# A change to a kernel

A Trainium2 kernel in raw Bass. Each change is traced through the code before it is run; then its result is given, and at the end why.

## The inputs

From the reference program:

~~~python
D_MODEL = 1024
BATCH = 1
SEQ = 512
DEPTH = 1
PLE_DIM = 256
HEAD_DIM = 64
D_CONF = 3 * D_MODEL // 8
D_SHORT = 3 * D_MODEL // 8
D_POOL = D_MODEL - D_CONF - D_SHORT
D_IN = 2 * D_CONF + 3 * D_SHORT + D_POOL
IN_SPLITS = tuple(int(v) for v in np.cumsum([D_CONF, D_CONF, D_SHORT, D_SHORT, D_SHORT]))
CONF_KERNEL = 31
SHORT_KERNEL = 3
POOL_WINDOWS = (2, 4, 8, 16)
N_POOL_GROUPS = len(POOL_WINDOWS)
POOL_GROUP = D_POOL // N_POOL_GROUPS
N_EXPERTS = 32
TOP_K = 4
D_EXPERT = D_MODEL
SWIGLU_LIMIT = 7.0
SWIGLU_ALPHA = 1.702
MOE_BLOCK = 128
LN_EPS = 1e-5
DEEPNORM_ALPHA = float((2 * DEPTH) ** 0.25)
DEEPNORM_BETA = float((8 * DEPTH) ** -0.25)
ATTN_WIDTH = D_MODEL // 2
ATTN_HEADS = 8
ATTN_HEAD_DIM = ATTN_WIDTH // ATTN_HEADS
DILATED_PAIRS = ((128, 1), (512, 4), (2048, 16))
ATTN_BLOCK = 128
ROPE_THETA = 10000.0
HGRN_WIDTH = D_MODEL - ATTN_WIDTH
HGRN_EXPAND = 128
HGRN_HEADS = HGRN_WIDTH // HGRN_EXPAND
HGRN_CHUNK = 16
NORM_EPS = 1e-6
def setup_inputs(seed=0):
    out = dict(first_inputs(seed))
    for name, value in second_inputs(seed + 1).items():
        if name != "x":
            out[name + "_2"] = value
    return out
def setup_inputs(seed=0):
    import zlib
    import numpy as np
    out = dict(_drawn_inputs(seed))
    spreads = {}
    factors = {'conv_a_b': 2.698,
     'ln_a_b': 3.908,
     'router_b': 2.71,
     'b_gate_up': 7.932,
     'b_down': 5.238,
     'norm1_w_2': 4.296,
     'hgrn_norm_w_2': 6.846,
     'norm2_w_2': 13.47,
     'final_norm_w_2': 7.444}
    for name, (base, spread) in spreads.items():
        noise = np.random.default_rng([zlib.crc32(name.encode()), seed]).standard_normal(out[name].shape)
        drawn = base * np.exp(spread * noise) if base else spread * noise
        out[name] = __import__('jax').numpy.asarray(drawn.astype(out[name].dtype))
    for name, factor in factors.items():
        out[name] = (out[name] * factor).astype(out[name].dtype)
    return out
~~~

## The kernel

This version passes the check below. Parts that the changes do not touch are left out, as marked.

~~~python
from contextlib import ExitStack
import numpy as np
import concourse.bass as bass
from concourse import mybir
ALU = mybir.AluOpType
ACT = mybir.ActivationFunctionType
AX = mybir.AxisListType
F32 = mybir.dt.float32
F32R = mybir.dt.float32r
I32 = mybir.dt.int32
U32 = mybir.dt.uint32
P = 128
S = 512
D = 1024
KT = D // P
TT = S // P
# ... lines 17 to 29 left out
TOP_GATE = float(LIMIT / (1.0 + np.exp(-SW_ALPHA * LIMIT)))
CAP = 96
BLOCKS = (S * TOPK + E * (CAP - 1)) // CAP
TABLE = BLOCKS + 4
LEAST_BLOCKS = -(-S * TOPK // CAP)
MAX_PER_EXPERT = -(-S // CAP)
META = 64
NB_META = 57
META_T = META - 1
META_LAST = META - 2
CHUNKS = 2
ROUNDS = 3
GU_PIECES = 8
PIECES = 12
# ... lines 44 to 49 stand in the diff
HEADS = 8
DH = 64
SCALE = DH ** -0.5
HG_HEADS = 4
LEVELS = 9
AHEAD = 4
TILE_LEVELS = 7
VT_STEPS = [3 * KT, 3 * KT + 4, 4 * KT] + [4 * KT + (3 * n + 1) // 2 for n in range(1, 22)] + [8 * KT] * 9
VT_ORDER = [(g, k) for g in range(4) for k in range(KT)] \
    + [(g, k) for half in range(2) for g in (4, 5) for k in range(4 * half, 4 * half + 4)] \
    + [(g, k) for g in (6, 7) for k in range(KT)]
VT_DONE = [next(u for u in range(HEADS * TT) if VT_STEPS[u + 1] > VT_ORDER.index((g, KT - 1))) for g in range(3, 8)]
O_AT = [24, 26, 28, 30]
FFN = 2816
# ... lines 64 to 66 left out
CH = 4096
HW = CH // 2
# ... lines 69 to 76 left out
AT_ROW = [q * S - P * (q * (q - 1) // 2) for q in range(TT + 1)]
AT_HEAD = AT_ROW[TT]
FFN_HALVES = FFN_T + FFN_T // 2
FRAW = 3
FPAIRS = 3
# ... lines 82 to 101 left out
def build(nc, a):
    ctx = ExitStack()
    with ctx:
        def sb(name, shape, dt=F32):
            return ctx.enter_context(nc.sbuf_tensor(name, shape, dt))
        def sem(name):
            return ctx.enter_context(nc.semaphore(name))
        parts = [CH, CH, CH, CH, 2 * CH]
        with ExitStack() as alias:
            ring_r = [alias.enter_context(nc.sbuf_tensor(f"ring_r{n}", [P, w], F32R)) for n, w in enumerate(parts)]
# ... lines 112 to 126 left out
        bank = [ctx.enter_context(nc.psum_tensor(f"bank{i}", [P, 512], F32)) for i in range(8)]
        def v(at, n):
            return room[:, at:at + n]
        def vr(at, n):
            return room_r[:, at:at + n]
        def ring_at(at, n, of=None):
            q = min(at // CH, 4)
            return (ring if of is None else of)[q][:, at - q * CH:at - q * CH + n]
        def slot(n):
            return ring_at(n * CH, CH)
# ... lines 137 to 141 left out
        before = cst[:, 2 * P:3 * P]
        xT = v(0, KT * S).rearrange("p (k t) -> p k t", k=KT)
        x_hi = ring_at(5 * CH, KT * S, ring_r).rearrange("p (k t) -> p k t", k=KT)
        x_lo = ring_at(4 * CH, KT * S, ring_r).rearrange("p (k t) -> p k t", k=KT)
        zw_raw = [None, slot(1), slot(3), slot(0), ring_at(CH, KT * P)]
        zw_lo = [None, ring_at(CH, CH, ring_r), ring_at(3 * CH, CH, ring_r), ring_at(0, CH, ring_r), ring_at(CH, KT * P, ring_r)]
        zw_hi = [None, ring_at(2 * CH, CH, ring_r), vr(20480, CH), vr(0, CH), ring_at(CH + KT * P, KT * P, ring_r)]
# ... lines 149 to 153 left out
        ppad = v(15980, 2 * PP).rearrange("p (i t) -> p i t", i=2)
        invcnt = v(17036, 2 * S).rearrange("p (i t) -> p i t", i=2)
        pwin = v(18060, 2 * PP).rearrange("p (i t) -> p i t", i=2)
        mu_a = v(19116, S)
        rs_a = v(19628, S)
        AV, AG, CG, BV, BG, PL = [0, 2, 4], [1, 3, 5], [6, 8, 10], [7, 9, 11], [14, 15, 16], [12, 13]
        mixT = [z[:, j, :] for j in AV + BG + PL]
        SPLIT = [0, 1, 2, 6, 7]
        mixT_hi = {k: vr(n * S, S) for n, k in enumerate(SPLIT)}
        mixT_lo = {k: vr(4096 + (AV + BG + PL)[k] * S, S) for k in SPLIT}
        WO_ROWS = [slice(6 * 512, 8 * 512), slice(0, 3 * 512)]
        wo_raw = [slot(2), slot(3)]
        wo_hi = [ring_at(n * CH, CH, ring_r) for n in range(2)]
        wo_lo = [ring_at(n * CH, CH, ring_r) for n in (2, 3)]
# ... lines 168 to 173 stand in the diff
        bdn = v(11264, D)
        GT = v(9216, S)
        oh = v(9728, TT * TOPK * E).rearrange("p (i k e) -> p i k e", i=TT, k=TOPK)
        ohw = v(10240, TT * TOPK * E).rearrange("p (i k e) -> p i k e", i=TT, k=TOPK)
        mask = v(10752, TT * E).rearrange("p (i e) -> p i e", i=TT)
        gmat = v(10880, TT * E).rearrange("p (i e) -> p i e", i=TT)
        pos = v(11008, TT * E).rearrange("p (i e) -> p i e", i=TT)
        logit = v(11136, TT * E).rearrange("p (i e) -> p i e", i=TT)
        cmp_be = v(4096, NB_META * E)
        plet = v(6656, S)
        lgT = v(6016, S)
        braw = v(20480, 4 * 512)
        bias_tab = vr(12288, 4 * 512)
        sel_cur = vr(7680, P)
# ... lines 188 to 198 left out
        raw_w = [ring_at(n * HW, HW) for n in range(PIECES)]
        w_lo = [ring_at(n * HW, HW, ring_r) for n in range(PIECES)]
        w_hi = [vr(at, HW) for at in (20480, 22528, 14336, 9216)]
# ... lines 202 to 222 left out
        uT_lo = [ring_at(4 * CH + HG_HEADS * AT_HEAD + n * S, S, ring_r) for n in range(6)] \
            + [ring_at(3 * CH + n * S, S, ring_r) for n in (0, 7)]
# ... lines 225 to 235 left out
        AT = ring_at(4 * CH, HG_HEADS * AT_HEAD)
        c2 = slot(3)
# ... lines 238 to 245 left out
        mixed_hi = [vr(15616, S), ring_at(3 * CH + 7 * S, S, ring_r), None, None] + [vr(8192 + k * S, S) for k in range(HG_HEADS)]
        hg_lo, hg_hi = (vr(at, HG_HEADS * S).rearrange("p (h t) -> p h t", h=HG_HEADS) for at in (0, 8192))
        wo_rows = [slice(0, 2 * S), slice(4 * S, 8 * S)]
        wo2_raw = [slot(2), slot(1)]
        wo2_lo = [ring_at(n * CH, CH, ring_r) for n in (2, 1)]
# ... lines 251 to 258 left out
        un2 = ring_at(4 * CH, CH).rearrange("p (i d) -> p i d", i=TT)
        u2T_hi = vr(0, KT * S).rearrange("p (k t) -> p k t", k=KT)
        u2T_lo = vr(20480, KT * S).rearrange("p (k t) -> p k t", k=KT)
        p_hi = [ring_at(n * CH, HW, ring_r) for n in range(RING2)]
        p_raw = [ring_at(n * CH + HW, HW) for n in range(RING2)]
        p_lo = [ring_at(n * CH + HW, HW, ring_r) for n in range(RING2)]
        fraw_w = [ring_at(n * HW, HW) for n in (0, 1, 6)]
        fpair = [ring_at(n * CH, CH, ring_r) for n in (5, 1, 2)]
        f_hi = [q[:, 0:HW] for q in fpair]
        f_lo = [q[:, HW:CH] for q in fpair]
        kt_hi, kt_lo = (ring_at(at, 4 * S, ring_r).rearrange("p (k t) -> p k t", k=4) for at in (4 * CH, 4 * CH + HW))
# ... lines 270 to 275 left out
        names = """xT_in consts_in xtok_in start_in ln_rows_in late_in table_zeroed h_out scattered y_out z_ready z_evac
            pads_ready conv_ready sq_ready mean_ready var_ready std_ready ln_a_ready sgl_ready pool_in_ready
            pool_ready short_ready zhi_done zlo_done lgT_ready pool_out_ready mixT_ready mix_ready mix_evac v1_ready s1_ready hn_ready hT_done_a
            hT_done_v hnT_ready h_ready router_ready mask_ready pos_ready e_ready ex_ready meta_ready dest_ready
            gm_ready gT_ready GT_ready pleg_ready plep_ready ple_parts ple_evac bdn_ready bdn_done idx_in sum_begun
# ... lines 281 to 290 left out
        raw_in = [sem(f"raw_in{n}") for n in range(PIECES)]
# ... lines 292 to 297 left out
        def chunk_cols(n):
            return {4: KT * P, 9: 2 * D}.get(n, CH)
        def chunk(eng, n):
            q = PRE_SLOT[n]
            eng.wait_ge(chunk_in[q], 16 * PRE_SLOT[0:n + 1].count(q))
            return slot(q)
        def after(b, s):
            return b * PIECES + (s + 1)
# ... lines 306 to 310 left out
        def at_cols(h, q, t, n):
            if t == q * P:
                at = (h * TT + q) * P
            else:
                at = HG_HEADS * S + h * (AT_HEAD - S) + AT_ROW[q] - q * P + t - (q + 1) * P
            return AT[:, at:at + n]
# ... lines 317 to 319 left out
        def out_rows(eng, n):
            q = 2 - n
            eng.wait_ge(chunk_in[q], 16 * (PRE_SLOT.count(q) + len(range(q, HALVES, RING2)) + 1))
            return slot(q).rearrange("p (k c) -> p k c", k=KT)
# ... lines 324 to 331 left out
        def _(sp):
            x_rows = a["xT"].rearrange("p (k t) -> p k t", k=KT)
            sp.dma_start(xT[:, 0:2, :], x_rows[:, 0:2, :]).then_inc(s["start_in"], 16)
            sp.dma_start(slot(0)[:, 0:CH // 4], a["wd"][0, :, 0:CH // 4]).then_inc(s["start_in"], 16)
            sp.dma_start(xT[:, 2:KT, :], x_rows[:, 2:KT, :]).then_inc(s["xT_in"], 16)
            sp.dma_start(slot(0)[:, CH // 4:CH // 2], a["wd"][0, :, CH // 4:CH // 2]).then_inc(s["xT_in"], 16)
            sp.dma_start(slot(0)[:, CH // 2:CH], a["wd"][0, :, CH // 2:CH]).then_inc(chunk_in[0], 16)
            for n in range(1, PRE):
                if n == 2:
                    sp.wait_ge(s["consts_in"], 16 * 9)
                if n in pre_used:
                    sp.wait_ge(s[pre_used[n][0]], pre_used[n][1])
                sp.dma_start(slot(PRE_SLOT[n])[:, 0:chunk_cols(n)], a["wd"][n, :, 0:chunk_cols(n)])\
                  .then_inc(chunk_in[PRE_SLOT[n]], 16)
            sp.wait_ge(s["meta_ready"], 3)
            T = sp.value_load(meta[0:1, META_T:META_T + 1], min_val=LEAST_BLOCKS, max_val=BLOCKS)
# ... lines 348 to 360 stand in the diff
            sp.wait_ge(s["h_ready"], 2 * TT)
            sp.dma_start(rowvec[:, 0:D], a["rows"][2:3, :].broadcast_to([P, D])).then_inc(s["ln_rows_in"], 16)
            sp.dma_start(rowvec[:, D:2 * D], a["rows"][3:4, :].broadcast_to([P, D])).then_inc(s["ln_rows_in"], 16)
            def more_loads(b):
                with sp.If(b[0] < T):
                    block_loads(b[0], False)
                    if b[1:]:
                        more_loads(b[1:])
            with sp.Fori(1, BLOCKS, ROUNDS) as b:
                more_loads([b + q for q in range(ROUNDS)])
            for n in range(HALVES):
                if n < RING2:
                    sp.wait_ge(s["used"], last * PIECES + (PLACE[2 * n + 1] + 1))
                else:
# ... lines 375 to 380 left out
                if n == 2:
                    sp.wait_ge(s["used"], last * PIECES + (PLACE[7] + 1))
# ... lines 383 to 385 left out
            for n in range(2):
                sp.wait_ge(s["vt_ready"], 4 + 4 * n)
                sp.dma_start(slot(2 - n), a["wo"][n]).then_inc(chunk_in[2 - n], 16)
            for f in range(FFN_HALVES):
                if f == 0:
                    sp.wait_ge(s["vt_ready"], 8)
                elif f == 2:
                    sp.wait_ge(s["sc_done"], HEADS * TT)
                    sp.wait_ge(s["oT_ready"], TT)
                elif f >= FRAW:
# ... lines 396 to 403 left out
            for n in range(2):
                part = slice(n * 512, (n + 1) * 512)
                sp.wait_ge(s["out_ready"], TT + n)
                sp.dma_start(a["out"][(TT - 1) * P:TT * P, part], outt[:, TT - 1, part]).then_inc(s["out_written"], 16)
            sp.wait_ge(s["out_written"], 16 * (TT + 1))
        @block.gpsimd
        def _(pool):
# ... lines 411 to 463 left out
            def block_pool(b, first):
# ... lines 465 to 467 left out
                if not first:
# ... lines 469 to 474 left out
            for i in range(TT):
                if i == TT - 1:
                    pool.wait_ge(s["pleg_ready"], 2 * TT)
# ... lines 478 to 491 left out
        def _(act):
# ... lines 493 to 502 left out
            def z_hi(c):
                chunk(act, c)
                act.activation(zw_hi[c], zw_raw[c], ACT.Copy).then_inc(s["zhi_done"], 1)
            act.wait_ge(s["xT_in"], 32)
            act.activation(x_hi[:, 0:KT // 2, :], xT[:, 0:KT // 2, :], ACT.Copy).then_inc(s["zhi_done"], 1)
            act.activation(x_hi[:, KT // 2:KT, :], xT[:, KT // 2:KT, :], ACT.Copy).then_inc(s["zhi_done"], 1)
            z_hi(1)
            for j in range(17):
# ... lines 511 to 514 left out
                act.activation(dst, bank[j % 4][:, :], ACT.Sigmoid if j in AG else ACT.Copy).then_inc(s["z_evac"], 1)
# ... lines 516 to 521 left out
            for rows in WO_ROWS:
                for n in range(2):
                    chunk(act, 5 + n)
                    act.activation(wo_hi[n][:, rows], wo_raw[n][:, rows], ACT.Copy).then_inc(s["zhi_done"], 1)
            def mix_hi(k):
                act.activation(mixT_hi[k], mixT[k], ACT.Copy).then_inc(s["zhi_done"], 1)
# ... lines 528 to 532 left out
            for i in range(2):
                act.wait_ge(s["pool_out_ready"], i + 1)
                act.activation(z[:, PL[i], :], bank[6 + i][:, :], ACT.Copy, scale=pcol("pool_scale", i))\
# ... lines 536 to 542 left out
            for i in range(NC_T):
                act.wait_ge(s["mixT_ready"], i + 1)
                mix_hi(i)
            for i in range(TT):
                act.wait_ge(s["v1_ready"], i + 1)
                act.activation(rstd[:, i:i + 1], mva[:, i, 1:2], ACT.Sqrt, bias=eps_ln).then_inc(s["s1_ready"], 1)
            act.wait_ge(s["mix_ready"], 2 * TT)
            act.dma_start(pT, a["pT"].rearrange("p (k t) -> p k t", k=2)).then_inc(s["late_in"], 16)
            act.dma_start(bdn[0:E, :], a["bdn"]).then_inc(s["late_in"], 16)
            for k in range(0, KT, 2):
                act.wait_ge(s["hnT_ready"], k + 1)
                act.activation(hT[:, k, :], bank[k][:, :], ACT.Identity, bias=pcol("ln1_b", k), scale=pcol("ln1_g", k))\
                   .then_inc(s["hT_done_a"], 1)
            act.wait_ge(s["router_ready"], 1)
# ... lines 557 to 562 stand in the diff
                    act.wait_ge(s["used"], after(end, PIECES + s_ - 4))
                elif not first or s_ >= 8:
                    act.wait_ge(s["used"], after(b, s_ - 4))
                elif s_ == 0:
                    act.wait_ge(s["bias_split"], 1)
                elif s_ == 1:
                    act.wait_ge(s["ple_evac"], 2 * TT)
                elif s_ in (4, 5):
                    act.wait_ge(s["used"], s_ - 3)
                elif s_ == 6:
                    act.wait_ge(s["plep_ready"], 2 * TT)
                elif s_ == 7:
                    act.wait_ge(s["bdn_ready"], 2 * TT)
                act.activation(w_hi[s_ % PAIRS], raw_w[ORDER[s_]], ACT.Copy)\
                   .then_inc(s["hi_done"], counted(first or end is not None, s_))
            def ple_gate(g):
                act.wait_ge(s["pleg_ready"], g + 1)
# ... lines 580 to 583 left out
                act.activation(pproj[g % 4], bank[3 + g % 2][:, :], ACT.Copy).then_inc(s["ple_parts"], 1)
            act.wait_ge(s["h_ready"], 2 * TT)
            act.wait_ge(s["hnT_ready"], KT)
            def gathered_hi(b):
                act.wait_ge(s["xt_ready"], b + 1)
                for q in range(2):
                    ins = act.activation(xT_hi[:, 4 * q:4 * q + 4, 0:CAP],
                                         xt_bank(b, q)[:, 0:4 * CAP].rearrange("p (k s) -> p k s", k=4), ACT.Copy)
                ins.then_inc(s["x_hi"], 1)
            for g in range(2 * TT):
                if g == 2 * TT - 1:
                    act.wait_ge(s["pleg_ready"], 2 * TT)
# ... lines 596 to 599 left out
                if g == 2:
                    act.wait_ge(s["gT_ready"], 1)
                    act.activation(GT[0:E, :], bank[6][0:E, :], ACT.Copy).then_inc(s["GT_ready"], 1)
                if g == 1:
                    act.wait_ge(s["bias_one"], 1)
                    act.activation(bias_tab, braw, ACT.Copy).then_inc(s["bias_hi"], 1)
# ... lines 606 to 612 left out
            def turned_hi(b, c):
                act.wait_ge(s["turned"], b * CHUNKS + (c + 1))
                act.activation(actT_hi[:, 4 * c:4 * c + 4, 0:CAP],
                               bank[4 + c][:, 0:4 * CAP].rearrange("p (k s) -> p k s", k=4), ACT.Copy)\
                   .then_inc(s["act_hi"], 1)
            def outputs(b):
                act.wait_ge(s["used"], after(b + 1, 3))
                act.wait_ge(s["idx_kept"], b * 2 + 2)
                for n in range(2):
                    act.activation(y_sb[0:CAP, n * 512:(n + 1) * 512], bank[6 + n][0:CAP, :], ACT.Copy,
                                   scale=gate_cur[0:CAP, :]).then_inc(s["y_copied"], 1)
            def first_chunk(b, first=False):
                sigmoids(b, 0)
                split_hi(b, 9, first)
                split_hi(b, 10, first)
                turned_hi(b, 0)
                split_hi(b, 11, first)
# ... lines 630 to 633 left out
            def half_hi(h):
                half_in(act, h)
                act.activation(p_hi[h % RING2], p_raw[h % RING2], ACT.Copy).then_inc(s["fhi_done"], 1)
# ... lines 637 to 675 left out
            def normed(i):
                act.wait_ge(s["x2_ready"], X2_ROOT[i])
                act.activation(un[:, i, :], h2[:, i, :], ACT.Copy, scale=rstd[:, 4 + i:5 + i]).then_inc(s["un_ready"], 1)
# ... lines 679 to 688 left out
            for k in range(KT):
                act.wait_ge(s["unT_ready"], k + 1)
                act.activation(uT_hi[:, k, :], bank[k][:, :], ACT.Copy, scale=pcol("norm1", k)).then_inc(s["uT_done_a"], 1)
# ... lines 692 to 694 left out
            for j in range(20):
# ... lines 696 to 698 left out
                elif j < 8:
                    act.activation(hF[:, (j - 4) * S:(j - 3) * S], bank[j % 2][:, :], ACT.Sigmoid).then_inc(s["hsig_ready"], 1)
                elif j < 12:
                    act.activation(hG[:, j - 8, :], bank[j % 2][:, :], ACT.Sigmoid).then_inc(s["hsig_ready"], 1)
                else:
# ... lines 704 to 706 left out
                    act.activation(raw[:, m % 2, :], bank[j % 2][:, :], ACT.Copy).then_inc(s["p_evac"], 1)
# ... lines 708 to 713 left out
            def vt_out(g):
# ... lines 715 to 717 left out
                act.activation(v_tok[:, g, :] if g < 4 else i_tok[:, g - 4, :], bank[6 + g % 2][:, :], ACT.Copy)\
                   .then_inc(s["vt_evac"], 1)
            def probs_out(u):
# ... lines 721 to 724 left out
                act.activation(pTa[i], bank[2 + u % 2][:, 0:(i + 1) * P], ACT.Copy).then_inc(s["pt_evac"], 1)
            def head_out(h):
                act.wait_ge(s["pv_ready"], TT * (h + 1))
                lo = (h % 2) * DH
                act.activation(mix_att[lo:lo + DH, h // 2, :], bank[5][lo:lo + DH, :], ACT.Copy)\
                   .then_inc(s["pv_evac"], 1)
            def hgrn_evac(j):
# ... lines 732 to 734 left out
                act.activation(on[:, j, :], bank[6 + j % 2][:, :], ACT.Copy)
# ... lines 736 to 746 left out
            def wo_part_hi(q, n):
                out_rows(act, n)
                act.activation(wo2_hi[n][q], wo2_raw[n][:, wo_rows[q]], ACT.Copy).then_inc(s["fhi_done"], 1)
            def head_pair_hi(k):
                act.wait_ge(s["pv_evac"], 2 * k + 2)
                act.activation(mixed_hi[k], mixed[k], ACT.Copy).then_inc(s["fhi_done"], 1)
# ... lines 753 to 758 left out
            for u in range(HEADS * TT):
                h, i = divmod(u, TT)
# ... lines 761 to 775 left out
                elif u in WO_AT[2:4]:
# ... lines 777 to 784 left out
            for j in range(TT):
                act.wait_ge(s["hmix_ready"], j + 1)
                act.activation(hg_hi[:, :, j * P:(j + 1) * P], mix_hg[:, :, j * P:(j + 1) * P], ACT.Copy).then_inc(s["fhi_done"], 1)
            def ffn_hi(f):
# ... lines 789 to 791 left out
                elif f >= 1:
                    act.wait_ge(s["o2_ready"], 2 * TT)
                act.activation(f_hi[f % FPAIRS], fraw_w[f % FRAW], ACT.Copy).then_inc(s["fhi_done"], 1)
            def tile_hi(k):
# ... lines 796 to 798 left out
                act.activation(kt_hi[:, k % 4, :], fact[:, k, :], ACT.Copy).then_inc(s["kt_hi"], 1)
# ... lines 800 to 806 left out
            for k in range(KT):
                act.wait_ge(s["unT_ready"], KT + k + 1)
                act.activation(u2T_hi[:, k, :], bank[k][:, :], ACT.Copy, scale=pcol("norm2", k)).then_inc(s["u2T_hi"], 1)
# ... lines 810 to 840 left out
        def _(pe):
            def accumulate(out, pairs):
                n = len(pairs)
                for k, (lhsT, rhs) in enumerate(pairs):
                    ins = pe.matmul(out, lhsT, rhs, start=(k == 0), stop=(k == n - 1))
                return ins
            def product(out, x_hi, x_lo, w_hi, w_lo, start, stop):
                pe.matmul(out, x_hi, w_hi, start=start, stop=False, skip_group_check=True)
                pe.matmul(out, x_hi, w_lo, start=False, stop=False, skip_group_check=True)
                return pe.matmul(out, x_lo, w_hi, start=False, stop=stop, skip_group_check=True)
            pe.wait_ge(s["start_in"], 32)
            w0 = slot(0).rearrange("p (q k c) -> p q k c", q=2, k=KT)
# ... lines 853 to 862 left out
            chunk(pe, 0)
            for j in range(2, 4):
                first_tile(j, range(KT)).then_inc(s["z_ready"], 1)
            def z_tile(j):
                c = j // 4
                pe.wait_ge(s["zlo_done"], 2 + c)
                pe.wait_ge(s["z_evac"], j - 3)
                hi, lo = (w[c].rearrange("p (k c) -> p k c", k=KT) for w in (zw_hi, zw_lo))
                at = (j % 4) * P
                for k in range(KT):
                    ins = product(bank[j % 4][:, :], hi[:, k, at:at + P], lo[:, k, at:at + P], x_hi[:, k, :], x_lo[:, k, :],
                                  k == 0, k == KT - 1)
                ins.then_inc(s["z_ready"], 1)
            def mix(g, tiles):
                i, n = divmod(g, 2)
                w = chunk(pe, 5 + n).rearrange("p (k c) -> p k c", k=KT)
# ... lines 879 to 886 left out
            accumulate(bank[4][:, :], [(ones, z[:, t, :]) for t in AV]).then_inc(s["asum_ready"], 1)
# ... lines 888 to 893 left out
            accumulate(bank[5][:, :], [(ones, z[:, t, :]) for t in AG]).then_inc(s["var_ready"], 1)
            mix(4, range(NC_T, 2 * NC_T))
            for i in range(2):
                pe.wait_ge(s["pool_in_ready"], i + 1)
                accumulate(bank[6 + i][:, :], [(poolw[:, i, :], z[:, PL[i], :])]).then_inc(s["pool_out_ready"], 1)
            pe.wait_ge(s["std_ready"], 1)
            mix(5, range(NC_T, 2 * NC_T))
            def mix_split(g, tiles):
                i, n = divmod(g, 2)
                hi, lo = (w[n].rearrange("p (k c) -> p k c", k=KT) for w in (wo_hi, wo_lo))
                for k in tiles:
                    ins = product(bank[g][:, :], mixT_hi[k][:, i * P:(i + 1) * P], mixT_lo[k][:, i * P:(i + 1) * P],
                                  hi[:, k, :], lo[:, k, :], False, k == NC_T - 1)
# ... lines 907 to 909 left out
                mix(g, range(NC_T, 2 * NC_T))
            pe.wait_ge(s["zlo_done"], 10)
            for g in range(2 * TT):
                mix_split(g, range(2 * NC_T, KT))
            pe.wait_ge(s["zlo_done"], 15)
            for g in range(2 * TT):
                mix_split(g, range(NC_T)).then_inc(s["mix_ready"], 1)
            pe.wait_ge(s["mix_evac"], 2 * TT)
            for i in range(TT):
                pe.wait_ge(s["hn_ready"], i + 1)
                for k in range(KT):
                    ins = pe.transpose(bank[k][:, i * P:(i + 1) * P], hn[:, i, k * P:(k + 1) * P], ident)
                    if i == TT - 1:
                        ins.then_inc(s["hnT_ready"], 1)
            pe.wait_ge(s["hT_done_a"], KT // 2)
# ... lines 925 to 931 stand in the diff
                accumulate(bank[3 + g % 2][:, :],
# ... lines 933 to 944 stand in the diff
            pe.wait_ge(s["late_in"], 32)
            ple_proj(0)
            pe.wait_ge(s["lgT_ready"], 1)
            for i in range(TT):
                ins = pe.transpose(bank[7][:, i * E:(i + 1) * E], lgT[0:E, i * P:(i + 1) * P], ident[0:E, 0:E])
            ins.then_inc(s["router_ready"], 1)
            ple_gate(0)
            pe.wait_ge(s["mask_ready"], 1)
            for i in range(TT):
                accumulate(bank[5][:, i * E:(i + 1) * E],
                           [(ones, mask[:, j, :]) for j in range(i)] + [(before, mask[:, i, :])])
            accumulate(bank[5][:, TT * E:(TT + 1) * E], [(ones, mask[:, j, :]) for j in range(TT)])\
                .then_inc(s["pos_ready"], 1)
            ple(1)
            pe.wait_ge(s["gm_ready"], 1)
# ... lines 960 to 968 left out
            def bias_down(g):
                i, n = divmod(g, 2)
# ... lines 971 to 976 left out
                accumulate(bdn_bank(g)[:, :], [(GT[0:E, i * P:(i + 1) * P], bdn[0:E, n * 512:(n + 1) * 512])])\
# ... lines 978 to 1006 left out
            def gate_up(b, s_, first=False):
                i = ORDER[s_]
                c, at = divmod(i, 4)
                pe.wait_ge(s["lo_done"], after(b, s_))
                hi, lo = (w.rearrange("p (k h n) -> p k h n", k=2, h=2) for w in (w_hi[s_ % PAIRS], w_lo[i]))
                for q in range(2):
                    k = 2 * at + q
                    for h in range(2):
                        ins = product(bank[2 * c + h][:, :], xT_hi[:, k, :], xT_lo[:, k, :],
                                      hi[:, q, h, :], lo[:, q, h, :], False, k == KT - 1)
                        if k == KT - 1 and h == 0:
                            ins.then_inc(s["gate_done"], 1)
                ins.then_inc(s["used"], counted(first, s_))
            def down(b, s_, edge=False):
# ... lines 1021 to 1023 left out
                hi, lo = (w.rearrange("p (r c) -> p r c", r=2) for w in (w_hi[s_ % PAIRS], w_lo[i]))
                for r in range(2):
                    k = 2 * d + r
                    for n in range(2):
                        ins = product(bank[6 + n][:, :], actT_hi[:, k, :], actT_lo[:, k, :],
                                      hi[:, r, n * 512:(n + 1) * 512], lo[:, r, n * 512:(n + 1) * 512],
# ... lines 1030 to 1035 left out
            def block_pe(b, first):
# ... lines 1037 to 1039 left out
                gate_up(b, 0, first)
                gate_up(b, 1, first)
                if not first:
# ... lines 1043 to 1045 left out
                if first:
# ... lines 1047 to 1055 left out
                if not first:
# ... lines 1057 to 1101 left out
            def p_tile(j):
                pe.wait_ge(s["flo_done"], j // 2 + 1)
                hi, lo = (w[j // 2 % RING2].rearrange("p (k c) -> p k c", k=KT) for w in (p_hi, p_lo))
                if 2 <= j < 6:
                    pe.wait_ge(s["p_evac_v"], j - 1)
                elif 6 <= j < 10:
                    pe.wait_ge(s["hsig_ready"], j - 1)
                elif 10 <= j < 14:
                    pe.wait_ge(s["p_evac_v"], j - 5)
                elif j >= 14:
                    pe.wait_ge(s["p_evac"], j - 13)
                c = (j % 2) * P
                for k in range(KT):
                    if j == 0:
                        pe.wait_ge(s["uT_done_v"], k + 1)
                    ins = product(bank[j % 2][:, :], hi[:, k, c:c + P], lo[:, k, c:c + P], uT_hi[:, k, :], uT_lo[k],
                                  k == 0, k == KT - 1)
                ins.then_inc(s["p_ready"], 1)
            def level(n):
# ... lines 1121 to 1125 left out
                for h in range(HG_HEADS):
                    q0 = h * S
                    if n <= TILE_LEVELS:
                        for j in range(TT):
                            at = q0 + j * P
                            ins = pe.matmul(bank[2 + h][:, j * P:(j + 1) * P], hK[:, at:at + P], hQ[:, at:at + P],
                                            start=True, stop=True)
                    elif n == TILE_LEVELS + 1:
                        for j in range(2):
                            at = q0 + 2 * j * P
                            ins = pe.matmul(bank[2 + h][:, j * P:(j + 1) * P], hK[:, at:at + P],
                                            hQ[:, at + P:at + 2 * P], start=True, stop=True)
# ... lines 1138 to 1149 left out
            def vt_step(n):
# ... lines 1151 to 1153 left out
                hi, lo = (w[h % RING2].rearrange("p (k c) -> p k c", k=4)[:, k % 4, :] for w in (p_hi, p_lo))
# ... lines 1155 to 1157 left out
                ins = product(bank[6 + g % 2][:, :], uT_hi[:, k, i * P:(i + 1) * P], uT_lo[k][:, i * P:(i + 1) * P], hi, lo,
# ... lines 1159 to 1178 left out
            def scores(u):
                h, i = divmod(u, TT)
                lo = (h % 2) * DH
# ... lines 1182 to 1184 left out
                pe.matmul(bank[u % 2][:, 0:(i + 1) * P], qkT[lo:lo + DH, m, i * P:(i + 1) * P],
                          qkT[lo:lo + DH, 4 + m, 0:(i + 1) * P], start=True, stop=True).then_inc(s["sc_ready"], 1)
            def probs_T(u):
                h, i = divmod(u, TT)
# ... lines 1189 to 1194 left out
            def values(u):
                h, i = divmod(u, TT)
                lo = (h % 2) * DH
# ... lines 1198 to 1200 left out
                for j in range(i + 1):
                    ins = pe.matmul(bank[5][lo:lo + DH, i * P:(i + 1) * P], v_tok[:, j, h * DH:(h + 1) * DH],
                                    pTa[i][:, j * P:(j + 1) * P], start=(j == 0), stop=(j == i), skip_group_check=True)
                ins.then_inc(s["pv_ready"], 1)
            def w_out(g, first, last):
                i, n = divmod(g, 2)
                w = out_rows(pe, n)
                for k in range(first, last):
                    at = slice(i * P, (i + 1) * P)
                    if k in OUT_HI:
                        q, r = (0, k) if k < 4 else (1, k - 4)
                        pe.wait_ge(s["flo_done"], HALVES + (4 if k < 4 else WO_PARTS))
                        ins = product(bank[g][:, :], mixed_hi[k][:, at], mixed_lo[k][:, at], wo2_hi[n][q][:, r * S:(r + 1) * S],
                                      wo2_lo[n][:, k * S:(k + 1) * S], k == 0, k == KT - 1)
                    else:
                        ins = pe.matmul(bank[g][:, :], mixed[k][:, at], w[:, k, :], start=False, stop=False, skip_group_check=True)
# ... lines 1217 to 1262 left out
            for f in range(FFN_T):
# ... lines 1264 to 1266 left out
                hi, lo = (w[f % FPAIRS].rearrange("p (k c) -> p k c", k=KT) for w in (f_hi, f_lo))
                for n in range(2):
                    for k in range(KT):
                        if f == 0 and n == 0:
                            pe.wait_ge(s["u2T_lo"], k + 1)
                        ins = product(bank[2 * (f % 2) + n][:, :], hi[:, k, n * P:(n + 1) * P], lo[:, k, n * P:(n + 1) * P],
# ... lines 1273 to 1275 left out
            def ffn_down(c, i, n):
                f = FFN_T + c
                hi, lo = (w[f % FPAIRS].rearrange("p (r c) -> p r c", r=2) for w in (f_hi, f_lo))
                for r in range(2):
                    k = 2 * c + r
                    ins = product(bank[2 * i + n][:, :], kt_hi[:, k % 4, i * P:(i + 1) * P],
                                  kt_lo[:, k % 4, i * P:(i + 1) * P], hi[:, r, n * 512:(n + 1) * 512],
                                  lo[:, r, n * 512:(n + 1) * 512], k == 0, k == FFN_T - 1)
# ... lines 1284 to 1305 left out
        def _(dve):
            step = Steps(dve, s["dve_steps"])
            def z_lo(c):
                dve.wait_ge(s["zhi_done"], 2 + c)
                dve.tensor_tensor(zw_lo[c], zw_raw[c], zw_hi[c].bitcast(F32), ALU.subtract).then_inc(s["zlo_done"], 1)
            for q in range(2):
                half = slice(q * KT // 2, (q + 1) * KT // 2)
                dve.wait_ge(s["zhi_done"], q + 1)
                dve.tensor_tensor(x_lo[:, half, :], xT[:, half, :], x_hi[:, half, :].bitcast(F32), ALU.subtract)\
                   .then_inc(s["zlo_done"], 1)
            z_lo(1)
            def shifted_sum(out, buf, lo, shift, hi=P):
                return dve.tensor_tensor(out[lo:hi], buf[lo:hi, POOL_PAD:PP], buf[lo:hi, POOL_PAD - shift:PP - shift],
# ... lines 1319 to 1356 left out
            for i in range(NC_T):
                dve.tensor_tensor(z[:, AV[i], :], z[:, AV[i], :], mu_a, ALU.subtract).then_inc(s["mean_ready"], 1)
            for i in range(2):
# ... lines 1360 to 1369 left out
                dve.tensor_tensor(dst, dst, src[:, POOL_PAD:PP], ALU.subtract).then_inc(s["pool_in_ready"], 1)
            def wo_low(rows, n, ready):
                dve.wait_ge(s["zhi_done"], ready)
                dve.tensor_tensor(wo_lo[n][:, rows], wo_raw[n][:, rows], wo_hi[n][:, rows].bitcast(F32), ALU.subtract)\
                   .then_inc(s["zlo_done"], 1)
            def mix_lo(k, ready):
                dve.wait_ge(s["zhi_done"], ready)
                dve.tensor_tensor(mixT_lo[k], mixT[k], mixT_hi[k].bitcast(F32), ALU.subtract).then_inc(s["zlo_done"], 1)
# ... lines 1378 to 1400 left out
            for i in range(TT):
                for n in range(2):
                    g = 2 * i + n
                    dve.wait_ge(s["mix_ready"], g + 1)
                    part = hn[:, i, n * 512:(n + 1) * 512]
                    dve.scalar_tensor_tensor(part, part, ALPHA, bank[g][:, :], ALU.mult, ALU.add)\
# ... lines 1407 to 1411 left out
                dve.tensor_scalar(hn[:, i, :], hn[:, i, :], mva[:, i, 0:1], rstd[:, i:i + 1], ALU.subtract, ALU.mult)\
                   .then_inc(s["hn_ready"], 1)
            for k in range(1, KT, 2):
                dve.wait_ge(s["hnT_ready"], k + 1)
                dve.tensor_scalar(hT[:, k, :], bank[k][:, :], pcol("ln1_g", k), pcol("ln1_b", k), ALU.mult, ALU.add)\
                   .then_inc(s["hT_done_v"], 1)
# ... lines 1418 to 1427 left out
            dve.tensor_tensor(gate[:, :, :], mv8[:, :, 0:TOPK], mv8[:, :, 0:1].broadcast_to([P, TT, TOPK]), ALU.subtract)\
# ... lines 1429 to 1445 left out
            step(dve.tensor_tensor(first_slot, end, nblk, ALU.subtract))
# ... lines 1447 to 1453 left out
            step(dve.tensor_scalar(whole, destf[:, :], 1.0 / CAP, 0.5 / CAP - 0.5, ALU.mult, ALU.add))
            step(dve.tensor_scalar(whole, whole, 12582912.0, None, ALU.add))
            step(dve.tensor_scalar(whole, whole, 12582912.0, None, ALU.subtract))
            step(dve.tensor_scalar(whole, whole, float(1 - CAP * TABLE), None, ALU.mult))
            step(dve.scalar_tensor_tensor(destf[:, :], destf[:, :], float(TABLE), whole, ALU.mult, ALU.add))
            dve.tensor_copy(dest[:, :], destf[:, :]).then_inc(s["dest_ready"], 1)
            be = cmp_be.rearrange("p (b e) -> p b e", e=E)
            step(dve.tensor_tensor(be, end.unsqueeze(1).broadcast_to([P, NB_META, E]),
                                   blockid[:, 0:NB_META].unsqueeze(2).broadcast_to([P, NB_META, E]), ALU.is_le))
            step(dve.tensor_reduce(metaf[:, 0:NB_META], be, AX.X, ALU.add))
            step(dve.tensor_scalar(metaf[:, 0:NB_META], metaf[:, 0:NB_META], float(E - 1), None, ALU.min))
            step(dve.tensor_scalar(sel_all, metaf[:, 0:NB_META], pcol("expert"), None, ALU.is_equal))
            dve.tensor_copy(meta[0:1, 0:NB_META], metaf[0:1, 0:NB_META]).then_inc(s["meta_ready"], 1)
            step(dve.tensor_scalar(metaf[0:1, META_LAST:META_LAST + 1], end[0:1, E - 1:E], -1.0, None, ALU.add))
# ... lines 1468 to 1473 stand in the diff
            def split_lo(b, s_, edge=False):
                i = ORDER[s_]
                dve.wait_ge(s["hi_done"], after(b, s_))
                dve.tensor_tensor(w_lo[i], raw_w[i], w_hi[s_ % PAIRS].bitcast(F32), ALU.subtract)\
                   .then_inc(s["lo_done"], counted(edge, s_))
            dve.wait_ge(s["h_out"], 16 * TT)
            def gathered_lo(b):
                dve.wait_ge(s["x_hi"], b + 1)
                for q in range(2):
                    ins = dve.tensor_tensor(xT_lo[:, 4 * q:4 * q + 4, 0:CAP],
                                            xt_bank(b, q)[:, 0:4 * CAP].rearrange("p (k s) -> p k s", k=4),
# ... lines 1485 to 1491 stand in the diff
                dve.wait_ge(s["ple_evac"], g + 1)
                dve.wait_ge(s["h_ready"], 2 * i + 2)
                step(dve.scalar_tensor_tensor(part, part, ALPHA, plet, ALU.mult, ALU.add))
            def biased(g):
                part = acc[:, g // 2, g % 2 * 512:(g % 2 + 1) * 512]
                dve.wait_ge(s["bdn_ready"], g + 1)
                dve.tensor_tensor(part, part, bdn_bank(g)[:, :], ALU.add).then_inc(s["bdn_done"], 1)
            for g in range(4):
                gated(g)
            for g in range(4, 2 * TT):
                if g == 2 * TT - 1:
                    gathered_lo(0)
                gated(g)
                if g == 2 * TT - 2:
# ... lines 1506 to 1511 left out
            def turned_lo(b, c):
                dve.wait_ge(s["act_hi"], b * CHUNKS + (c + 1))
                dve.tensor_tensor(actT_lo[:, 4 * c:4 * c + 4, 0:CAP],
                                  bank[4 + c][:, 0:4 * CAP].rearrange("p (k s) -> p k s", k=4),
                                  actT_hi[:, 4 * c:4 * c + 4, 0:CAP].bitcast(F32), ALU.subtract)\
# ... lines 1517 to 1526 left out
            def first_chunk(b, first=False):
                activations(b, 0)
                split_lo(b, 9, first)
                split_lo(b, 10, first)
                turned_lo(b, 0)
                split_lo(b, 11, first)
# ... lines 1533 to 1561 left out
            def combine(i):
# ... lines 1563 to 1570 left out
                for q in range(2):
                    part = slice(q * 512, (q + 1) * 512)
                    ins = dve.scalar_tensor_tensor(acc[:, i, part], bank[2 * i + q][:, :], mva[:, i, 0:1], rowvec[:, part],
                                                   ALU.subtract, ALU.mult)
# ... lines 1575 to 1588 left out
            def half_lo(h):
                dve.wait_ge(s["fhi_done"], h + 1)
                dve.tensor_tensor(p_lo[h % RING2], p_raw[h % RING2], p_hi[h % RING2].bitcast(F32), ALU.subtract)\
# ... lines 1592 to 1611 left out
            for k in range(KT):
                dve.wait_ge(s["uT_done_a"], k + 1)
                dve.scalar_tensor_tensor(uT_lo[k], bank[k][:, :], pcol("norm1", k), uT_hi[:, k, :].bitcast(F32),
                                         ALU.mult, ALU.subtract).then_inc(s["uT_done_v"], 1)
# ... lines 1616 to 1620 left out
            step(dve.tensor_tensor(e0, l0, top, ALU.subtract))
            dve.tensor_tensor(e1, l1, top, ALU.subtract).then_inc(s["lb_ready"], 1)
# ... lines 1623 to 1627 left out
            for j in range(4):
                part = hQ[:, j * S:(j + 1) * S]
                dve.wait_ge(s["hsig_ready"], j + 1)
                dve.tensor_tensor(part, part, bank[j % 2][:, :], ALU.mult).then_inc(s["p_evac_v"], 1)
# ... lines 1632 to 1634 left out
            for j in range(4):
                part = hF[:, j * S:(j + 1) * S]
                dve.wait_ge(s["hsig_ready"], 5 + j)
                step(dve.tensor_scalar(part, part, lb1[:, j:j + 1], lb[:, j:j + 1], ALU.mult, ALU.add))
                ins = dve.tensor_scalar(hK[:, j * S:(j + 1) * S], part, -1.0, 1.0, ALU.mult, ALU.add)
# ... lines 1640 to 1651 left out
            for n in range(LEVELS + 1):
# ... lines 1653 to 1657 left out
                elif n < LEVELS:
# ... lines 1659 to 1670 left out
                for h in range(HG_HEADS):
# ... lines 1672 to 1676 left out
                    elif n == TILE_LEVELS + 1:
# ... lines 1678 to 1707 left out
            def wo_part_lo(q, n, part):
                dve.wait_ge(s["fhi_done"], HALVES + part)
                dve.tensor_tensor(wo2_lo[n][:, wo_rows[q]], wo2_raw[n][:, wo_rows[q]], wo2_hi[n][q].bitcast(F32), ALU.subtract)\
                   .then_inc(s["flo_done"], 1)
            def head_pair_lo(k, part):
                dve.wait_ge(s["fhi_done"], HALVES + part)
                dve.tensor_tensor(mixed_lo[k], mixed[k], mixed_hi[k].bitcast(F32), ALU.subtract).then_inc(s["flo_done"], 1)
# ... lines 1715 to 1719 left out
            for u in range(HEADS * TT):
# ... lines 1721 to 1728 left out
                elif u - 1 in WO_AT[2:4]:
# ... lines 1730 to 1732 left out
            for q in range(2):
                part = on[:, 2 * q:2 * q + 2, :].rearrange("p j (h c) -> p (j h) c", h=HG_HEADS)
                dve.tensor_tensor(part, part, hms[:, 8 * q:8 * q + 8].unsqueeze(2).broadcast_to([P, 8, P]), ALU.mult)\
# ... lines 1736 to 1738 left out
            def hmix_lo(j):
                part = slice(j * P, (j + 1) * P)
                dve.wait_ge(s["fhi_done"], HALVES + 7 + j)
                dve.tensor_tensor(hg_lo[:, :, part], mix_hg[:, :, part], hg_hi[:, :, part].bitcast(F32), ALU.subtract)\
# ... lines 1743 to 1750 left out
            def ffn_lo(f):
                dve.wait_ge(s["fhi_done"], HALVES + WO_PARTS + f + 1)
                dve.tensor_tensor(f_lo[f % FPAIRS], fraw_w[f % FRAW], f_hi[f % FPAIRS].bitcast(F32), ALU.subtract)\
                   .then_inc(s["flo_done"], 1)
            def tile_lo(k):
                dve.wait_ge(s["kt_hi"], k + 1)
                dve.tensor_tensor(kt_lo[:, k % 4, :], fact[:, k, :], kt_hi[:, k % 4, :].bitcast(F32), ALU.subtract)\
                   .then_inc(s["kt_lo"], 1)
            ffn_lo(0)
            for i in range(TT):
                for n in range(2):
                    g = 2 * i + n
                    dve.wait_ge(s["o2_ready"], g + 1)
                    part = h2[:, i, n * 512:(n + 1) * 512]
                    dve.tensor_tensor(part, part, bank[g][:, :], ALU.add).then_inc(s["h3_ready"], 1)
# ... lines 1766 to 1768 left out
            for k in range(KT):
                dve.wait_ge(s["u2T_hi"], k + 1)
                dve.scalar_tensor_tensor(u2T_lo[:, k, :], bank[k][:, :], pcol("norm2", k), u2T_hi[:, k, :].bitcast(F32),
                                         ALU.mult, ALU.subtract).then_inc(s["u2T_lo"], 1)
# ... lines 1773 to 1788 left out
            def added(i, n):
                part = h2[:, i, n * 512:(n + 1) * 512]
                dve.tensor_tensor(part, part, bank[2 * i + n][:, :], ALU.add).then_inc(s["h3_ready"], 1)
            def scaled(i, part):
                dve.scalar_tensor_tensor(outt[:, i, part], h2[:, i, part], rstd[:, 4 + i:5 + i], rowvec[:, part], ALU.mult, ALU.mult)\
                   .then_inc(s["out_ready"], 1)
            for i in range(TT - 1):
# ... lines 1796 to 1800 left out
                scaled(i, slice(0, D))
# ... lines 1802 to 1810 left out
            for n in range(2):
                scaled(i, slice(n * 512, (n + 1) * 512))
# ... lines 1813 to 1844 left out
def kernel(**inputs):
# ... lines 1846 to 1854 left out
    def pack(chunks):
        out = np.zeros((len(chunks), P, CH), np.float32)
# ... lines 1857 to 1870 left out
    gu = gu.transpose(0, 5, 1, 3, 2, 4, 6).reshape(E, GU_PIECES, P, HW)
    dn = x["w_down"][0].reshape(E, 4, 2, P, D).transpose(0, 1, 3, 2, 4).reshape(E, 4, P, HW)
# ... lines 1873 to 1877 left out
    arrays["wp"] = np.stack([cols(w2, [a + q, a + q + 1]) for a in (12, 16, 24, 0, 4) for q in (0, 2)]
                            + [w[:, q * HW:(q + 1) * HW] for w in vi for q in range(2)])
# ... lines 1880 to 1890 left out
    for g in range(4):
        lo = (g % 2) * 64
        poolw[g // 2, lo:lo + 64, lo:lo + 64] = x["pool_w"][0, g]
# ... lines 1894 to 1914 left out
~~~

## The check

Each version is built for the chip and then run in the instruction-level simulator with its race detector on. The run must end, and the outputs must be finite and agree with the reference within bounds. A version can fail by a data race, a semaphore race, a deadlock, NaN or inf, wrong values, a read of memory that it has not written, or a refusal by the build. The simulator fills memory that was never written with NaN and refuses most reads of bytes that still belong to an earlier tile.

## Change 1, to the kernel above

~~~diff
--- before.py
+++ after.py
@@ -44,6 +44,7 @@
 ORDER = [0, 1, 10, 11, 2, 3, 4, 5, 6, 7, 8, 9]
 PLACE = [ORDER.index(i) for i in range(PIECES)]
 PAIRS = 4
+FIRST_LOADS = [0, 10, 11, 1, 2, 3, 4, 5, 7, 8, 9, 6]
 X2_FIRST = [1, 3, 6, 8]
 X2_SECOND = [2, 5, 9, 10]
 X2_ROOT = [4, 7]
@@ -168,6 +169,11 @@
         hn = v(20480, TT * D).rearrange("p (i d) -> p i d", i=TT)
         acc = v(16384, TT * D).rearrange("p (i d) -> p i d", i=TT)
         hT = v(0, KT * S).rearrange("p (k t) -> p k t", k=KT)
+        hT_hi = ring_at(2 * CH, KT * S, ring_r).rearrange("p (k t) -> p k t", k=KT)
+        hT_lo = [ring_at(at + k * S, S, ring_r) for at in (HW, 3 * CH + HW) for k in range(KT // 2)]
+        pg_raw = slot(4)
+        pg_hi = ring_at(CH, CH, ring_r)
+        pg_lo = ring_at(4 * CH, CH, ring_r)
         pT = v(15360, 2 * S).rearrange("p (k t) -> p k t", k=2)
         sgate = [v(22528 + n * S, S) for n in range(4)]
         pproj = [v(14336, S), v(14848, S), v(8192, S), v(8704, S)]
@@ -348,13 +354,15 @@
             last = sp.value_load(meta[0:1, META_LAST:META_LAST + 1], min_val=LEAST_BLOCKS - 1, max_val=BLOCKS - 1)
             def block_loads(b, first):
                 expert = sp.value_load(meta[0:1, bass.ts(b, 1)], min_val=0, max_val=E - 1)
-                for i in range(PIECES):
+                for i in FIRST_LOADS if first else range(PIECES):
                     if not first:
                         sp.wait_ge(s["used"], after(b, PLACE[i]) if i >= 10 else after(b - 1, PLACE[i]))
+                    elif i == 10:
+                        sp.wait_ge(s["pleg_ready"], TT)
+                    elif i == 1:
+                        sp.wait_ge(s["pleg_ready"], 2 * TT)
                     elif i == 6:
                         sp.wait_ge(s["plep_ready"], 2 * TT)
-                    elif i == 8:
-                        sp.wait_ge(s["pleg_ready"], 2 * TT)
                     sp.dma_start(raw_w[i], a["wmoe"][bass.ts(expert, 1), i].rearrange("o p n -> (o p) n"))\
                       .then_inc(raw_in[i], 16)
             block_loads(0, True)
@@ -557,6 +565,13 @@
             act.activation(lgT[0:E, :], bank[0][0:E, :], ACT.Copy).then_inc(s["lgT_ready"], 1)
             act.wait_ge(s["e_ready"], 1)
             act.activation(gate[:, :, :], gate[:, :, :], ACT.Exp).then_inc(s["ex_ready"], 1)
+            act.wait_ge(s["hT_done_v"], KT // 2)
+            act.wait_ge(s["hT_done_a"], KT // 2)
+            for q in range(2):
+                part = slice(4 * q, 4 * q + 4)
+                act.activation(hT_hi[:, part, :], hT[:, part, :], ACT.Copy).then_inc(s["zhi_done"], 1)
+            chunk(act, 8)
+            act.activation(pg_hi, pg_raw, ACT.Copy).then_inc(s["zhi_done"], 1)
             def split_hi(b, s_, first=False, end=None):
                 landed(act, b, s_)
                 if end is not None:
@@ -925,7 +940,7 @@
             pe.wait_ge(s["hT_done_v"], KT // 2)
             accumulate(bank[0][0:E, :], [(rw[:, k, :], hT[:, k, :]) for k in range(KT)]).then_inc(s["router_ready"], 1)
             def ple_proj(g):
-                i, n = divmod(g, 2)
+                n, i = divmod(g, TT)
                 w = chunk(pe, 9)[:, 0:2 * D].rearrange("p (k c) -> p k c", k=2)
                 if g >= 2:
                     pe.wait_ge(s["ple_parts"], g - 1)
@@ -933,12 +948,21 @@
                            [(pT[:, k, i * P:(i + 1) * P], w[:, k, n * 512:(n + 1) * 512]) for k in range(2)])\
                     .then_inc(s["plep_ready"], 1)
             def ple_gate(g):
-                i, n = divmod(g, 2)
-                w = chunk(pe, 7 + n).rearrange("p (k c) -> p k c", k=KT)
+                n, i = divmod(g, TT)
+                at = slice(i * P, (i + 1) * P)
                 if g == 2 * TT - 1:
                     pe.wait_ge(s["ple_parts"], g - 1)
-                accumulate(bank[1 + g % 2][:, :], [(hT[:, k, i * P:(i + 1) * P], w[:, k, :]) for k in range(KT)])\
-                    .then_inc(s["pleg_ready"], 1)
+                if n == 0:
+                    w = chunk(pe, 7).rearrange("p (k c) -> p k c", k=KT)
+                    accumulate(bank[1 + g % 2][:, :], [(hT[:, k, at], w[:, k, :]) for k in range(KT)])\
+                        .then_inc(s["pleg_ready"], 1)
+                    return
+                hi, lo = (w.rearrange("p (k c) -> p k c", k=KT) for w in (pg_hi, pg_lo))
+                pe.wait_ge(s["zlo_done"], 19)
+                for k in range(KT):
+                    ins = product(bank[1 + g % 2][:, :], hT_hi[:, k, at], hT_lo[k][:, at], hi[:, k, :], lo[:, k, :],
+                                  k == 0, k == KT - 1)
+                ins.then_inc(s["pleg_ready"], 1)
             def ple(g):
                 ple_proj(g)
                 ple_gate(g)
@@ -1468,6 +1492,13 @@
             dve.tensor_copy(meta[0:1, META_LAST:META_LAST + 1], metaf[0:1, META_LAST:META_LAST + 1])\
                .then_inc(s["meta_ready"], 1)
             dve.tensor_copy(meta[0:1, META_T:META], end[0:1, E - 1:E]).then_inc(s["meta_ready"], 1)
+            for q in range(2):
+                part = slice(4 * q, 4 * q + 4)
+                dve.wait_ge(s["zhi_done"], 16 + q)
+                dve.tensor_tensor(ring_at((0, 3 * CH)[q] + HW, HW, ring_r).rearrange("p (k t) -> p k t", k=KT // 2), hT[:, part, :], hT_hi[:, part, :].bitcast(F32), ALU.subtract)\
+                   .then_inc(s["zlo_done"], 1)
+            dve.wait_ge(s["zhi_done"], 18)
+            dve.tensor_tensor(pg_lo, pg_raw, pg_hi.bitcast(F32), ALU.subtract).then_inc(s["zlo_done"], 1)
             dve.wait_ge(s["bias_hi"], 1)
             dve.tensor_tensor(bias_tab[E:2 * E, :], braw[E:2 * E, :], bias_tab[E:2 * E, :].bitcast(F32), ALU.subtract)\
                .then_inc(s["bias_split"], 1)
@@ -1485,7 +1516,7 @@
                                             xT_hi[:, 4 * q:4 * q + 4, 0:CAP].bitcast(F32), ALU.subtract)
                 ins.then_inc(s["x_lo"], 1)
             def gated(g):
-                i, n = divmod(g, 2)
+                n, i = divmod(g, TT)
                 part = acc[:, i, n * 512:(n + 1) * 512]
                 dve.wait_ge(s["ple_parts"], g + 1)
                 dve.tensor_tensor(plet, sgate[g % 4], pproj[g % 4], ALU.mult).then_inc(s["ple_evac"], 1)
~~~

### Trace

1. The diff in order.
   - A constant `FIRST_LOADS` orders the first block's twelve pieces.
   - Five views are added: `hT_hi` (slot 2), `hT_lo` (upper halves of slots 0 and 3), `pg_raw` (slot 4), `pg_hi` (slot 1), `pg_lo` (slot 4).
   - The SP `block_loads` gets new waits on `pleg_ready` for pieces 10 and 1, and loses the wait for piece 8.
   - ACT adds two `hT_hi` copies and one `pg_hi` copy, each adding 1 to `zhi_done`.
   - PE `ple_proj` and `ple_gate` go column half first. Groups 4 to 7 become split products behind `zlo_done` 19.
   - DVE adds two `hT` subtractions and one `pg` subtraction, each adding 1 to `zlo_done`.
   - DVE `gated` takes the new group order.

2. `FIRST_LOADS` = 0, 10, 11, 1, 2, 3, 4, 5, 7, 8, 9, 6. Every number 0 to 11 occurs once, so each `raw_in[i]` still receives its 16 for block 0. This closes.

3. Where do the new views lie against `raw_w[n] = ring_at(n * HW, HW)`? With HW = 2048, slot 0 upper is piece 1, slot 1 is pieces 2 and 3, slot 2 is pieces 4 and 5, slot 3 upper is piece 7, slot 4 is pieces 8 and 9, and slot 5 is pieces 10 and 11. `hT_lo[0..3]` fills 2048..4095 of slot 0, and `hT_lo[4..7]` fills 2048..4095 of slot 3. `KT * S` is 4096, exactly one slot for `hT_hi`. All views stay in one ring part, slot 4 being the lower half of the double part. Bounds close.

4. Can a first-block load overwrite a split operand in use? Pieces 1, 2, 3, 4, 5, 7, 8 and 9 are issued after `sp.wait_ge(s["pleg_ready"], 2 * TT)`, the last gate product, which covers every view in step 3. Piece 0 is slot 0 lower, outside `hT_lo`. Pieces 10 and 11 wait for `pleg_ready` 4, the end of groups 0 to 3, the only users of chunk 7. Piece 6 keeps `plep_ready` 8; chunk 9 is `2 * D` = 2048 columns, which fits slot 3 lower beside `hT_lo`. The slot numbers of chunks 7 to 9 (`PRE_SLOT`) are left out, but `pg_raw = slot(4)` and the old piece 8 and piece 6 waits agree with this layout.

5. Who last used those slots before? `wo_hi` held slots 0 and 1, and `wo_lo` slots 2 and 3, read by `mix_split`. ACT passes `act.wait_ge(s["mix_ready"], 2 * TT)` before the new copies, and DVE waits `mix_ready` g + 1 up to 8 in its residual loop. The PSUM page of the Trainium skill has MATMULs finish in program order, so the eighth increment covers all `wo` reads. These overwrites are ordered.

6. ACT operands: `hT_hi` copies read `hT`, whose even tiles come from ACT itself and odd tiles from DVE. The lines `act.wait_ge(s["hT_done_v"], KT // 2)` and `act.wait_ge(s["hT_done_a"], KT // 2)` cover both. `chunk(act, 8)` waits for the DMA that fills the raw weights. Both outputs are F32R SBUF views, written before their first read under the `hi` names.

7. `zhi_done` by hand: `x_hi` gives 2, `z_hi` for chunks 1 to 4 gives 4 (6), the `WO_ROWS` loop gives 2 × 2 (10), and `mix_hi` for the five entries of `SPLIT` gives 5 (15). The new copies make 16, 17 and 18. DVE waits `16 + q`, that is 16 and 17, then 18. Each wait names the producing copy.

8. `pg_lo` lies on `pg_raw`: the subtraction reads `pg_raw` and writes the same addresses from equal starts. The VectorE page's hazard concerns partial overlap, and a two-input `tensor_tensor` has no two-port mode. ACT has finished reading by `zhi_done` 18. PE no longer reads chunk 8 raw. This in-place write closes.

9. `zlo_done` by hand. `x_lo`: 2 increments. `z_lo(c)` for c = 1 to 4: 4 more, total 6, agreeing with `pe.wait_ge(s["zlo_done"], 2 + c)` whose last value is 6 at j = 16. The first `wo` rows (tiles 6 and 7) for n = 0, 1 give 8, and `mix_lo(6)`, `mix_lo(7)` give 10, agreeing with the PE wait of 10 before `range(2 * NC_T, KT)`. The second rows give 12, and `mix_lo` 0, 1, 2 give 15, agreeing with the PE wait of 15. The calls on the DVE side are partly left out, but every `lo` tile that PE reads is counted by then, and the definitions shown match 15.

10. The added DVE work: the loop `for q in range(2)` gives 16 and 17, and the `pg_lo` subtraction gives 18. No further `zlo_done` increment is printed. PE asks:
    `pe.wait_ge(s["zlo_done"], 19)`
    Could another increment arrive? The users of `zlo_done` are the z tiles, `wo_lo`, `mixT_lo` and now the gate split, and all are counted. A sixteenth earlier increment would need a sixth split mix tile or a further `wo` part; `SPLIT` has five entries and `WO_ROWS` two, against two `n`. The total is 18.

11. What follows at the wait? Groups 0 to 3 take the n = 0 branch and return before it. Group 4 (n = 1, i = 0) reaches it, and PE stops with the count at 18. `pleg_ready` stays at 4. SP passes piece 10 and stops at piece 1 on `pleg_ready` 8. ACT stops in `ple_gate(4)` on `pleg_ready` 5, and DVE stops in `gated(4)` on `ple_parts` 5, if not earlier. Nothing left anywhere raises `zlo_done`.

12. Remaining places. `n, i = divmod(g, TT)` is the same in `ple_proj`, `ple_gate` and `gated`, so group g means the same tile and half on PE and DVE; `h_ready` is waited at `2 * i + 2`, which still covers tile i. Banks `1 + g % 2` and `3 + g % 2` are unchanged by group number. Products keep `start` on k = 0 alone and one bank of 512 columns. No earlier fault stands out.

13. Weighing: the buffer overlays and `zhi_done` counts close. The one finding is a wait one above the final value of its semaphore. It does not depend on schedule, and is met at the fifth gate group. The forecast is that PE waits for ever and the run stops in a deadlock.

Verdict before the run: it deadlocks (chance of passing: 4 in 100).

### Result

The version deadlocked.

~~~text
DeadlockException: Deadlock detected!
simulate(): machine quiescent with 41 timeline(s) still parked — deadlock:
  core 0 I-1154: parked on SemWait { wait: SyncWait { sync_type: semaphore, id: 147, ant_name: Some("pleg_ready"), wait_mode: sem_ge_imm, wait_value: Some(5), wait_reg: None }, receive_overhead_ns: 4 }
  core 0 I-2944: parked on SemWait { wait: SyncWait { sync_type: semaphore, id: 124, ant_name: Some("zlo_done"), wait_mode: sem_ge_imm, wait_value: Some(19), wait_reg: None }, receive_overhead_ns: 29 }
~~~

## Trying a fix

Steps 9 to 11 found it: `zlo_done` reaches 15 before the change and 18 with its three subtractions, so I-2944, parked on `zlo_done` 19, is PE's gate wait, and I-1154, parked on `pleg_ready` 5, waits for the fifth gate product behind it. The wait must name 18, the count after `pg_lo`.

~~~diff
--- before.py
+++ after.py
@@ -959,5 +959,5 @@
                     return
                 hi, lo = (w.rearrange("p (k c) -> p k c", k=KT) for w in (pg_hi, pg_lo))
-                pe.wait_ge(s["zlo_done"], 19)
+                pe.wait_ge(s["zlo_done"], 18)
                 for k in range(KT):
                     ins = product(bank[1 + g % 2][:, :], hT_hi[:, k, at], hT_lo[k][:, at], hi[:, k, :], lo[:, k, :],
~~~

With 18, PE goes on once DVE has written both halves of `hT_lo` and then `pg_lo`, the last increment in DVE's order, and each of them waited for its ACT copy. No count or address changes. The remaining risk is a fault hidden by the stop: first-block loads or sections left out that still assume the old group order, such as ACT's evacuation of the gates. The steps on overlays and counts found none, so a pass is likely. Chance of passing: 85 in 100.

The patched version passed the check.

The pass confirms that `zlo_done` reaches 18 and that the loads, overlays and regrouped gates behind the wait run clean in the simulator; the patched version was not run on a chip. The patch cures the fault and gives up no part of the change: 18 still waits for all three added subtractions. The 15 before them rests partly on left-out DVE calls, which the try did not mark as likely. No other printed wait needs mending.

## Why change 1 failed

The deciding rule comes from the code's arithmetic and the message: on a semaphore that only rises, a `wait_ge` above its final value is never met. Before the change these lines were safe because the gate products read `hT` and the raw chunks directly, and the last printed PE wait on `zlo_done`, 15, was within the count. A chip would hang too, as the Trainium skill's page on debugging hangs lists an unsatisfiable set of semaphore waits among the usual causes (not run).

The trace in hindsight. The forecast of a deadlock was right. Steps 9 and 10 decided it, and they hold. Step 9 rested partly on DVE calls that are left out, checked by the PE waits of 6, 10 and 15; the pass at 18 shows that at least 18 arrive, and the hang at 19 that no nineteenth does before the stop. Step 4 inferred the slots of chunks 7 to 9, since `PRE_SLOT` is left out; the patched version, whose overlays are the same, raised no fault in the simulator there. Step 11's predicted stop on `pleg_ready` 5 is in the message.

To carry over. When a change adds producers to a counting semaphore and a wait with a literal value, add up every increment that can arrive while that wait has not yet passed, the new ones included, and compare the total with the literal.
